# A change to a kernel

A Trainium2 kernel in Tile. Each change is traced through the code before it is run; then its result is given, and at the end why.

## The inputs

From the reference program:

~~~python
D_MODEL = 1024
BATCH = 1
SEQ = 512
DEPTH = 1
DEC_BATCH = 8
DEC_SEQ = 4
PAST_LEN = 512
PAGE_SIZE = 128
D_MIX = D_MODEL
H_ATT = 4
ATT_DQ = 64
ATT_KDIM = 2 * ATT_DQ
ATT_DV = D_MIX // 2 // H_ATT
H_ML = 4
ML_DH = D_MIX // 2 // H_ML
FFN_DIM = 2816
NUM_BUCKETS = 32
MAX_DISTANCE = 128
Q_BLOCK = 128
MLSTM_CHUNK = 64
EPS = 1e-6
D_IN = H_ATT * (2 * ATT_KDIM + ATT_DV) + 4 * H_ML * ML_DH + 2 * H_ML
kernel_name = 'hymba_diffattn_mlstm_macaron_step'
_drawn_inputs = setup_inputs
def setup_inputs(seed: int = 0) -> dict:
    key = jax.random.key(seed)
    ks = jax.random.split(key, 24)
    n_pages = PAST_LEN // PAGE_SIZE
    n_used = DEC_BATCH * n_pages
    n_phys = n_used + n_used // 4
    def nrm(k, shape, s):
        return jax.random.normal(k, shape, jnp.float32) * s
    x_prompt = nrm(ks[0], (BATCH, SEQ, D_MODEL), 1.0)
    x_sample = nrm(ks[1], (DEC_BATCH, DEC_SEQ, D_MODEL), 1.0)
    cache_k = nrm(ks[2], (DEPTH, n_phys, PAGE_SIZE, H_ATT, ATT_KDIM), 1.0)
    cache_v = nrm(ks[3], (DEPTH, n_phys, PAGE_SIZE, H_ATT, ATT_DV), 1.0)
    state_C = nrm(ks[4], (DEPTH, DEC_BATCH, H_ML, ML_DH, ML_DH), 0.1)
    state_n = nrm(ks[5], (DEPTH, DEC_BATCH, H_ML, ML_DH), 0.1)
    state_m = nrm(ks[6], (DEPTH, DEC_BATCH, H_ML), 1.0)
    page_table = jax.random.permutation(ks[7], n_phys)[:n_used].reshape(DEC_BATCH, n_pages).astype(jnp.int32)
    rel_bias = nrm(ks[8], (NUM_BUCKETS, H_ATT), 0.5)
    norm_gains = 1.0 + nrm(ks[9], (DEPTH, 6, D_MODEL), 0.05)
    ffn_w_gate = nrm(ks[10], (DEPTH, 2, D_MODEL, FFN_DIM), D_MODEL ** -0.5)
    ffn_w_up = nrm(ks[11], (DEPTH, 2, D_MODEL, FFN_DIM), D_MODEL ** -0.5)
    ffn_w_down = nrm(ks[12], (DEPTH, 2, FFN_DIM, D_MODEL), FFN_DIM ** -0.5)
    w_in = nrm(ks[13], (DEPTH, D_MODEL, D_IN), D_MODEL ** -0.5)
    b_i = nrm(ks[14], (DEPTH, 1, H_ML), 0.1)
    b_f = jnp.linspace(3.0, 6.0, H_ML, dtype=jnp.float32)[None, None, :] + nrm(ks[15], (DEPTH, 1, H_ML), 0.1)
    b_gates = jnp.concatenate([b_i, b_f], axis=1)
    lam_q = nrm(ks[16], (DEPTH, 2, ATT_DQ), 0.1)
    lam_k = nrm(ks[17], (DEPTH, 2, ATT_DQ), 0.1)
    attn_norm = 1.0 + nrm(ks[18], (DEPTH, ATT_DV), 0.05)
    mlstm_norm = 1.0 + nrm(ks[19], (DEPTH, ML_DH), 0.05)
    w_out = nrm(ks[20], (DEPTH, D_MIX, D_MODEL), D_MIX ** -0.5)
    return {'x_prompt': x_prompt, 'x_sample': x_sample, 'cache_k': cache_k, 'cache_v': cache_v,
            'state_C': state_C, 'state_n': state_n, 'state_m': state_m, 'page_table': page_table,
            'rel_bias': rel_bias, 'norm_gains': norm_gains, 'ffn_w_gate': ffn_w_gate, 'ffn_w_up': ffn_w_up,
            'ffn_w_down': ffn_w_down, 'w_in': w_in, 'b_gates': b_gates, 'lam_q': lam_q, 'lam_k': lam_k,
            'attn_norm': attn_norm, 'mlstm_norm': mlstm_norm, 'w_out': w_out}
def setup_inputs(seed=0):
    import zlib
    import numpy as np
    out = dict(_drawn_inputs(seed))
    spreads = {}
    factors = {'lam_q': 8.0, 'lam_k': 15.978, 'mlstm_norm': 2.971, 'attn_norm': 3.76}
    for name, (base, spread) in spreads.items():
        noise = np.random.default_rng([zlib.crc32(name.encode()), seed]).standard_normal(out[name].shape)
        drawn = base * np.exp(spread * noise) if base else spread * noise
        out[name] = __import__('jax').numpy.asarray(drawn.astype(out[name].dtype))
    for name, factor in factors.items():
        out[name] = (out[name] * factor).astype(out[name].dtype)
    return out
~~~

## The kernel

This version passes the check below. Parts that the changes do not touch are left out, as marked.

~~~python
import math
from contextlib import ExitStack
import numpy as np
import concourse.bass as bass
import concourse.tile as tile
from concourse import mybir
from concourse.bass import IndirectOffsetOnAxis
F32 = mybir.dt.float32
F32R = mybir.dt.float32r
I32 = mybir.dt.int32
AF = mybir.ActivationFunctionType
ALU = mybir.AluOpType
AX = mybir.AxisListType
PSUM = bass.MemoryType.PSUM
D = 1024
SEQ = 512
NB = 8
NT = 4
NS = NB * NT
T = SEQ + NS
HA = T // 2
HB = T - HA
BLOCKS = tuple(tuple((c + t, min(128, HA - t)) for t in range(0, HA, 128)) for c in (0, HA))
# ... lines 24 to 28 left out
DQ = 64
FFN = 2816
KT = D // 128
KF = FFN // 128
BAND = slice(128 - NS, 128)
WK = 4
PLAIN = 4
KEEP = 16
# ... lines 37 to 43 stand in the diff
WARM = 15
SETUP = ("t00 t01 t02 t03 t04 h00 h01 a00 h02 w00 a01 t05 h03 a02 t06 t07 m04 h04 w04 w10 d03 h05 h06 a05 m14 "
         "w14 h07 d04 a06 m04 a07 w20 w24 m14 m23 q0 q0 q0 q0 t10 t11 h10 d10 q0 m21 t12 h11 d11 q0 "
         "q1 m21 t13 h12 d12 q0 q1 m21 t14 h13 d13 q0 q1 m21 t15 h14 d14 q1 m21 t16 h15 d15 q1 t17 h16 d16 q1 "
         "h17 d17 q1 s01")
NQ = 2
AHEAD = 3
NBK = 32
# ... lines 52 to 62 left out
class _Pack:
    def __init__(self):
        self.cols = {}
        self.parts = []
        self.w = 0
    def add(self, name, a):
        a = np.asarray(a, np.float32)
        self.cols[name] = (self.w, a.shape[0], a.shape[1])
        self.parts.append((self.w, a))
# ... lines 72 to 118 left out
class _Side:
    def __init__(self):
        self.queues = {}
        self.active = {}
        self.width = {}
# ... lines 124 to 127 left out
    def add(self, name, gen):
        self.queues[name].append(gen)
    def step(self, *names):
        for name in names or self.queues:
            q, act = self.queues[name], self.active[name]
            while q and len(act) < self.width[name]:
                act.append(q.pop(0))
            for g in list(act):
                if next(g, StopIteration) is StopIteration:
                    act.remove(g)
# ... lines 138 to 143 left out
def _take(gen, n):
    for _ in range(n):
        next(gen)
def _run(*gens):
    while gens:
        gens = [g for g in gens if next(g, StopIteration) is not StopIteration]
class _Halves:
    def __init__(self, *tiles):
        self.tiles = tiles
    def __getitem__(self, key):
        p, k, *c = key
        if isinstance(k, slice):
            a, b = k.indices(KT)[:2]
            assert a // WK == (b - 1) // WK
            k, i = slice(a % WK, a % WK + b - a), a // WK
# ... lines 159 to 164 stand in the diff
        self.nc = tc.nc
        self.i = ins
        self.o = outs
        self.ctx = ctx
        self.cb, self.cm, self.cs = _constants()
    def cols(self, half):
        return slice(0, HA) if half == 0 else slice(HA, T)
    def hw(self, half):
        return HA if half == 0 else HB
    def load_raw(self, src, cols):
        nk = src.shape[1]
        t = self.raw.tile([128, 8, 256], F32, name="raw")
        self.nc.sync.dma_start(out=t[:, 0:nk, 0:cols], in_=src)
        return t
    def split(self, raw, nk, c0, pool=None, step=WK, into=None, r0=0):
        wh, wl = into or self.w_tiles(pool)
        w = []
        for k0 in range(0, nk, step):
            n = min(step, nk - k0)
            r = slice(r0 + k0, r0 + k0 + n)
            self.parts(raw[:, k0:k0 + n, c0:c0 + 128], wh[:, r], wl[:, r])
            w += [(wh[:, k, :], wl[:, k, :]) for k in range(r.start, r.stop)]
        return w
    def parts(self, src, high, low):
        self.nc.scalar.copy(out=high, in_=src)
        self.nc.vector.tensor_tensor(out=low, in0=src, in1=high.bitcast(F32), op=ALU.subtract)
    def w_tiles(self, pool=None):
        return [(pool or self.wt).tile([128, KT, 128], F32R, name=name) for name in ("wh", "wl")]
    def mm3(self, ps, w, xh, xl, k0, first, last):
        nc = self.nc
        for k, (wh, wl) in enumerate(w):
# ... lines 196 to 204 left out
    def acc_tile(self, half):
        return self.acc.tile([128, 512], F32, name="acc")[:, 0:self.hw(half)]
    def smp_tile(self, half):
        return self.smp.tile([128, 512], F32, name="smp")[:, 0:self.hw(half)]
    def ps_tile(self):
        return self.aux.tile([128, 512], F32, name="aux")
# ... lines 211 to 218 left out
        ps = self.ps_tile()
        self.nc.tensor.matmul(ps[:, 0:n], lhsT=self.ones, rhs=ss, start=True, stop=True)
        self.rstd_act(ps[:, 0:n], D, out)
    def h_tiles(self, half, ffn=False):
# ... lines 223 to 225 left out
    def h_high(self, half, k, gi, hh, xk=None):
        xk = self.X[:, k, self.cols(half)] if xk is None else xk
        self.nc.scalar.activation(out=hh[:, k, :], in_=xk, func=AF.Copy, scale=self.gain[:, gi * KT + k:gi * KT + k + 1])
    def h_low(self, half, k, gi, hh, hl, xk=None):
# ... lines 230 to 232 left out
    def h_sums(self, hs, half, adder=None):
# ... lines 234 to 236 left out
        for k in range(KT):
            if k == 0:
                sq = ss
            elif adder and half:
                sq = self.tmp.tile([128, HA], F32, name="sqe", bufs=4)[:, 0:n]
            else:
                sq = self.tmp.tile([128, HA], F32, name="sq", bufs=3)[:, 0:n]
            nc.scalar.activation(out=sq, in_=self.X[:, k, self.cols(half)], func=AF.Square)
            if k:
                eng = adder if adder and (half == 0 or k < 5) else nc.vector
# ... lines 247 to 261 left out
    def post_evac(self, ps, m, half, gi, first, add=False, minus=False):
# ... lines 263 to 269 left out
        sq = ss if first else self.tmp.tile([128, HA], F32, name="sqe", bufs=4)[:, 0:self.hw(half)]
# ... lines 271 to 299 left out
    def ffn_views(self, li):
        return [self.i[n][0, li].rearrange("(k p) m -> p k m", p=128)
                for n in ("ffn_w_gate", "ffn_w_up", "ffn_w_down")]
    def ffn_first(self, li, between=None, lead=None):
        raws = lead or [self.raw.tile([128, 8, 256], F32, name="raw") for _ in range(2)]
        for sub in range(2):
            cs = slice(sub * 128, sub * 128 + 128)
            n = WK if sub == 0 and between else KT
            for k0 in range(0, KT, n):
                for t, w in zip(raws, self.ffn_views(li)):
                    if lead is not None and sub == k0 == 0 and t is raws[0]:
                        continue
                    self.nc.sync.dma_start(out=t[:, k0:k0 + n, cs], in_=w[:, k0:k0 + n, cs])
                    if between and sub and t is raws[0]:
                        between()
        return raws
    def ffn_weights(self, li, first=None, skip=0):
        wg, wu, _ = self.ffn_views(li)
        for mc in range(PLAIN // 2):
            cs = slice(mc * 256, mc * 256 + 256)
            if mc == 0:
                rg, ru = first or self.ffn_first(li)
            else:
                rg = self.load_raw(wg[:, :, cs], 256)
                ru = self.h8.tile([128, 8, 256], F32, name="h8")
                self.nc.sync.dma_start(out=ru, in_=wu[:, :, cs])
            for sub in range(2):
                for r in (rg, ru):
                    if skip:
                        skip -= 1
# ... lines 330 to 355 stand in the diff
        def less(out, x, y):
            nc.vector.tensor_tensor(out=out, in0=x, in1=y, op=ALU.subtract)
        def neither(out, x, y):
            nc.vector.scalar_tensor_tensor(out=out, in0=x, scalar=-1.0, in1=y, op0=ALU.mult, op1=ALU.subtract)
        for p in order:
            for i, (n11, n12, n21, n22) in enumerate(ns):
                if p == 5:
                    less(n11, n11, n12)
                elif p == 6:
                    neither(n11, n22, n11)
                elif p == 7:
                    less(n12, n22, n12)
                elif p == 4:
                    neither(n21, n21, n11)
                pool, name = places[p][i]
                x = pool.tile([128, 2, WK, HALF], F32R, name=name)
                t[p].append(x)
                self.parts({1: n11, 5: n11, 6: n11, 2: n21, 7: n12, 3: n22, 4: n21}[p], x[:, 0], x[:, 1])
                yield
    def seven(self, ps, p, w, cs=slice(0, 128), first=False, last=False):
        nc = self.nc
        wh, wl = w
        n = WK * len(self.t[p])
        for k in range(n):
            high, low = (self.t[p][k // WK][:, a, k % WK, :] for a in range(2))
            st = first and k == 0
            sp = last and k == n - 1
            nc.tensor.matmul(ps, lhsT=wh[:, k, cs], rhs=high, start=st, stop=False, skip_group_check=True)
# ... lines 384 to 448 stand in the diff
        gen, ready = ws
        def weight():
            return ready.pop(0) if ready else next(gen)
        with ExitStack() as ctx:
# ... lines 453 to 459 stand in the diff
                nc.vector.tensor_tensor(out=sg, in0=pg, in1=self.rs(hs, half), op=ALU.mult)
                if early:
                    t = self.tmp.tile([128, HA], F32, name="sqe", bufs=4)[:, 0:n]
                    nc.scalar.activation(out=t, in_=sg, func=AF.Exp, scale=-1.0)
                    nc.scalar.activation(out=t, in_=t, func=AF.Ln, bias=1.0)
                    nc.scalar.activation(out=t, in_=t, func=AF.Exp, scale=-1.0)
                    nc.vector.tensor_tensor(out=sg, in0=sg, in1=t, op=ALU.mult)
                else:
                    nc.scalar.activation(out=sg, in_=sg, func=AF.Silu)
                sgs[m, half] = sg
            def upper_out(pu, m, half):
                sg = sgs.pop((m, half))
                uu = self.tmp.tile([128, HA], F32, name="sqe", bufs=4)[:, 0:self.hw(half)]
                nc.vector.tensor_tensor(out=uu, in0=pu, in1=self.rs(hs, half), op=ALU.mult)
                nc.vector.tensor_tensor(out=uu, in0=uu, in1=sg, op=ALU.mult)
                nc.gpsimd.dma_start(out=spill[:, m, self.cols(half)], in_=uu)
# ... lines 476 to 490 left out
            if not lead:
                first = [self.mmh(p, x, hs, 0) for p, x in zip((pg, pu, pn), w)]
                _run(first[0])
                next(before)
                for g in first[1:]:
                    _run(g)
                self.rs(hs, 0)
            ps = [self.acc_tile(1), self.acc_tile(1), self.ps_tile()[:, 0:HB]]
            second = [self.mmh(p, x, hs, 1) for p, x in zip(ps, w)]
            for k in range(WK):
                if k == 1 and not lead:
                    lead_out()
                for g in second:
                    next(g)
# ... lines 505 to 512 left out
            pn = self.ps_tile()[:, 0:HA]
            self.rs(hs, 1)
            _run(self.mmh(pn, w, hs, 0))
            gate_out(ps[0], 0, 1)
            upper_out(ps[1], 0, 1)
            gate_out(ps[2], 1, 1)
            upper_out(pn, 1, 0)
            upper(1, 1, w)
            if lead:
                _run(lead)
            xd = tc.dram_tile([128, KT, T], F32, name="x_ffn%d" % li)
# ... lines 524 to 585 stand in the diff
        places = {1: (t, t), 5: (h8, h8), 6: (t, h8), 2: (h8, t), 7: (t, t), 4: (h8, h8), 3: (t, t)}
        halves = [slice(0, HALF), slice(HALF, T)]
        quarters = [tuple(ns[2 * a + i][:, :, c] for a in range(2) for c in halves) for i in range(2)]
        making = self.factors(places, quarters, (1, 5, 6, 2, 7, 4, 3))
        def rows_of(a, j, up, n=KH):
            c = 512 * up + 256 * j
            return wd[:, a * KH:a * KH + n, c:c + 256]
        def raw(a, up, n=KH, pool=None):
            ts = []
            for j in range(2):
                x = pool(j) if pool else self.raw.tile([128, 8, 256], F32, name="raw")
                nc.sync.dma_start(out=x[:, 0:n], in_=rows_of(a, j, up, n))
                ts.append(x)
            return ts
        def more(ts, j, a, up):
            nc.gpsimd.dma_start(out=ts[j], in_=rows_of(a, j, up), accum_op=ALU.add)
        def parted(ts, i, n=KH):
            w = self.w_tiles()
            self.parts(ts[i // 2][:, 0:n, i % 2 * 128:i % 2 * 128 + 128], *(x[:, 0:n] for x in w))
            return w
        def plain(ps, w, half, k0, n, first, last):
            sl = halves[half]
            wh, wl = w
            for k in range(k0, k0 + n):
                h, low = (x[:, sl] for x in rows[KEEP + k])
                nc.tensor.matmul(ps, lhsT=wh[:, k, :], rhs=h, start=first and k == k0, stop=False, skip_group_check=True)
                nc.tensor.matmul(ps, lhsT=wh[:, k, :], rhs=low, start=False, stop=False, skip_group_check=True)
                self.last_mm = nc.tensor.matmul(ps, lhsT=wl[:, k, :], rhs=h, start=False,
                                                stop=last and k == k0 + n - 1, skip_group_check=True).ins
        u = raw(2, 1, OWN)
        g0 = raw(0, 0, KH, lambda j: self.x_tile(j, (128, KH, 256)))
        sums = raw(0, 1, KH, lambda j: late.tile([128, KH, 256], F32, name="late%d" % li))
        for j in range(2):
            more(sums, j, 1, 1)
        lead = [(i, 1, [0, 1]) for i in range(4)] + [(i, 0, [0]) for i in range(4)]
        held = []
# ... lines 622 to 628 stand in the diff
                u = raw(2, 0, OWN)
# ... lines 630 to 636 stand in the diff
            if i < 2 and up:
                _take(making, 2)
        close()
        g1 = raw(1, 0)
        a = []
        left = {5: sums, 1: g0, 6: sums, 2: g1, 7: g0}
        for p in DOWN:
            if p == 7:
                u1 = raw(1, 1)
                left[4] = u1
            for i in range(4):
                w = parted(left[p], i)
                if p == 1:
                    a.append(self.acc_tile(0) if i < 3 else self.smp_tile(0))
                ps = self.ps_tile()[:, 0:HALF] if p in (5, 2) else a[i]
                if i % 2 and p in (5, 6):
                    more(sums, i // 2, p - 5, 0)
                if i % 2 and p == 6:
                    more(g0, i // 2, 0, 1)
                self.seven(ps, p, w, first=p in (5, 1, 2), last=p in (5, 2, 4))
                m0, m1 = y[0][:, i, :], y[1][:, i, :]
                if p == 5:
                    nc.scalar.copy(out=m1, in_=ps)
                    x = y[1][:, 4 + i, :]
                    nc.vector.tensor_tensor(out=x, in0=ps, in1=x, op=ALU.add)
                elif p == 1:
                    nc.vector.tensor_tensor(out=m0, in0=ps, in1=m0, op=ALU.add)
                elif p == 6:
# ... lines 665 to 678 left out
        u = raw(2, 0, OWN, None if li else lambda j: self.ha.tile([128, OWN, 256], F32, name="ha"))
# ... lines 680 to 688 left out
    def next_h(self, gi, weights, take):
        hs = [None, None]
        ws = (weights, [])
        def steps():
# ... lines 693 to 704 left out
    def memory(self):
        nc, tc, ec = self.nc, self.tc, self.ctx.enter_context
        self.per = ec(tc.tile_pool(name="per", bufs=1))
        self.h8 = ec(tc.tile_pool(name="h8", bufs=4))
        self.raw = ec(tc.tile_pool(name="raw", bufs=2))
        self.wt = ec(tc.tile_pool(name="wt", bufs=3))
        self.tmp = ec(tc.tile_pool(name="tmp", bufs=2))
        self.rp = ec(tc.tile_pool(name="rp", bufs=1))
        self.acc = ec(tc.tile_pool(name="accp", bufs=3, space=PSUM))
        self.aux = ec(tc.tile_pool(name="auxp", bufs=3, space=PSUM))
        self.smp = ec(tc.tile_pool(name="smpp", bufs=2, space=PSUM))
        per = self.per
        self.xp = ec(tc.tile_pool(name="xp", bufs=1))
        self.X = _Halves(self.x_tile(0), self.x_tile(1))
        self.base = per.tile([128, self.cb.w], F32, name="base")
        self.ident = self.base[:, 0:128]
        self.gain = per.tile([128, 48], F32, name="gain")
        self.minus = per.tile([128, 48], F32, name="minus")
# ... lines 723 to 726 left out
    def x_tile(self, i, shape=(128, WK, T), dtype=F32):
        return self.xp.tile(list(shape), dtype, name="X%d" % i)
    def setup(self):
# ... lines 730 to 733 left out
        xp = self.i["x_prompt"][0]
# ... lines 735 to 741 left out
        raws = [self.raw.tile([128, 8, 256], F32, name="raw") for _ in range(2)]
# ... lines 743 to 754 left out
        first = self.ffn_first(0, second, raws)
        gp = self.smp.tile([128, 512], F32, name="smp")
        for _ in range(WARM):
# ... lines 758 to 761 left out
        for gi in (1, 5):
# ... lines 763 to 774 left out
        def parts(half, k):
            hh, hl = hs[half][:2]
            self.h_high(half, k, 0, hh, xps[half, k])
            self.h_low(half, k, 0, hh, hl, xps[half, k])
        def copy(half, k, f):
            f(out=self.X[:, k, self.cols(half)], in_=xps.pop((half, k)))
# ... lines 781 to 784 left out
        ps = self.acc_tile(0), self.smp_tile(0), self.smp_tile(0)
        products = [self.mmh(*a, hs, 0) for a in zip(ps, w)]
        parted = {}
        def split(a, k0):
            if a not in parted:
                parted[a] = self.w_tiles()
            w[a].extend(self.split(first[a % 2][:, k0:], WK, a // 2 * 128, into=parted[a], r0=k0))
        def step(a, n):
            _take(products[a], n)
        jobs = {"t": turn, "h": parts, "w": split, "m": step, "s": sums, "q": lambda a: next(squares[a]),
# ... lines 795 to 811 left out
        ps = self.ps_tile()
# ... lines 813 to 819 left out
    def mix_consts(self, mp, gk):
# ... lines 821 to 844 left out
        rows = gk.tile([128, 2], I32, name="rows")
        nc.vector.tensor_copy(out=rows, in_=scv("rows"))
# ... lines 847 to 860 left out
        ps = self.ps_tile()
# ... lines 862 to 882 left out
    def gate_weights(self):
        nc = self.nc
        win = self.i["w_in"][0].rearrange("(k p) m -> p k m", p=128)
        raw = self.rp.tile([128, 8, 8], F32, name="raw_gates")
        nc.sync.dma_start(out=raw, in_=win[:, :, 28 * 128:28 * 128 + 8])
        w = []
        wh = self.wt.tile([128, KT, 128], F32R, name="wh")
        for k0 in range(0, KT, WK):
# ... lines 891 to 901 left out
        for k, (high, both) in enumerate(w):
# ... lines 903 to 910 left out
    def gates(self, mp, gk, ig, lf):
# ... lines 912 to 972 left out
        for _ in range(6):
            yield
        ps = self.ps_tile()
# ... lines 976 to 991 left out
        rows = ex[:, 2].rearrange("a h t -> a (h t)")
# ... lines 993 to 998 left out
        ps = self.ps_tile()
# ... lines 1000 to 1011 left out
        nc.scalar.copy(out=self.ds, in_=ds)
# ... lines 1013 to 1018 left out
        ps = self.ps_tile()
# ... lines 1020 to 1026 left out
        ps = self.acc_tile(half)
# ... lines 1028 to 1037 left out
        for half in range(2):
# ... lines 1039 to 1042 left out
        ps = self.ps_tile()
        for b in range(4):
            nc.tensor.transpose(ps[:, b * 128:b * 128 + 128], src[:, b * 128:b * 128 + 128], self.ident)
        nc.scalar.copy(out=dst, in_=ps.rearrange("p (b d) -> p b d", b=4))
    def head_out(self, y, rows, which):
        nc = self.nc
        ps = self.ps_tile()
# ... lines 1050 to 1074 left out
    def key_parts(self, k):
        nc = self.nc
        self.ks = [self.pg.tile([128, 528], F32R, name="cs", bufs=2)[:, 0:SEQ] for _ in range(2)]
        for c, kc in enumerate(self.ks):
            own, other = self.comp(c)
            nc.scalar.copy(out=kc[own], in_=k[own, 0:SEQ])
            nc.vector.tensor_tensor(out=kc[other], in0=k[own, 0:SEQ], in1=kc[own].bitcast(F32), op=ALU.subtract)
    def query_parts(self, q):
        nc = self.nc
        self.qt = qt = self.pg.tile([128, 4, 128], F32R, name="vb", bufs=1)
        for c in range(2):
            own, other = self.comp(c)
# ... lines 1087 to 1128 left out
        ps = self.ps_tile()
# ... lines 1130 to 1132 left out
        nc.scalar.copy(out=aT[:, 0:n], in_=ps[:, 0:n])
# ... lines 1134 to 1156 left out
        ahead = [page(0, 4 * g + j, pg) for g, pg, j in todo[:AHEAD]]
        dm = self.mcv("dmask")
        for g in range(2):
            lg = self.smp.tile([128, 512], F32, name="smp")
# ... lines 1161 to 1173 left out
                        ps = self.smp.tile([128, 512], F32, name="smp")
# ... lines 1175 to 1188 left out
                    ps = self.smp.tile([128, 512], F32, name="smp")
# ... lines 1190 to 1197 left out
            ln = self.smp.tile([128, 512], F32, name="smp")
# ... lines 1199 to 1216 left out
            s2 = self.pg.tile([128, 128], F32, name="s2", bufs=1)
            nc.vector.tensor_scalar(out=s2, in0=self.mcv("sel2"), scalar1=z[:, 2:3], scalar2=None, op0=ALU.mult)
            yield
            ps = self.smp.tile([128, 512], F32, name="smp")
# ... lines 1221 to 1225 left out
            ps2 = self.smp.tile([128, 512], F32, name="smp")
# ... lines 1227 to 1231 left out
            po = self.smp.tile([128, 512], F32, name="smp")
# ... lines 1233 to 1255 left out
            ps = self.smp.tile([128, 512], F32, name="smp")
# ... lines 1257 to 1294 left out
        ps = self.ps_tile()
# ... lines 1296 to 1304 left out
        last = None
# ... lines 1306 to 1352 left out
        ahead = [next(self.states), next(self.states)]
        ps = self.ps_tile()
        sm = self.sm.rearrange("p a h t -> p (a h t)")
        last = [sm[:, a * 128 + 32 * h - 96:a * 128 + 32 * h + 32] for a in (1, 2)]
# ... lines 1357 to 1380 left out
        ns = self.ps_tile()
# ... lines 1382 to 1404 left out
        ps = self.ps_tile()
# ... lines 1406 to 1415 left out
        ps = self.ps_tile()
# ... lines 1417 to 1428 left out
        ps = self.acc_tile(half)
# ... lines 1430 to 1444 left out
    def mix(self, hs, ws, gpost, finish, before):
# ... lines 1446 to 1449 left out
        xd = tc.dram_tile([128, KT, T], F32, name="x_keep")
# ... lines 1451 to 1460 left out
        with ExitStack() as ctx:
# ... lines 1462 to 1489 left out
                    low = self.tmp.tile([128, HA], F32, name="sqe", bufs=4)[0:36, 0:self.hw(half)]
# ... lines 1491 to 1517 left out
            self.pg = ec(tc.tile_pool(name="pg", bufs=2))
# ... lines 1519 to 1572 left out
            def gated(c0, c1):
                for h in range(H):
                    y = self.X[:, H + h, c0:c1]
                    nc.vector.tensor_tensor(out=y, in0=y, in1=og[h][:, c0:c1], op=ALU.mult)
# ... lines 1577 to 1615 left out
        self.ha = self.ctx.enter_context(tc.tile_pool(name="ha1", bufs=4))
        with tc.tile_pool(name="wt2", bufs=KT - KEPT) as pool:
# ... lines 1618 to 1632 left out
        xt = [self.ha.tile([128, 2, D], F32, name="ha") for _ in range(3)]
        few = HA - 256
        spots = (BLOCKS[0], ((HA, few), (HA + few, 128), (HA + few + 128, 128)))
        blocks = [[(t0, n, xt[2][0:n, half, :] if n < 128 else xt[half][:, (t0 - half * HA) // 128, :])
                   for t0, n in spots[half]] for half in range(2)]
        def plain(t0, n, x, kk):
            ps = self.ps_tile()
            for k in range(4):
                nc.tensor.transpose(ps[0:n, k * 128:k * 128 + 128], self.X[:, kk * 4 + k, t0:t0 + n], self.ident)
            nc.scalar.copy(out=x[0:n, kk * 512:kk * 512 + 512], in_=ps[0:n, :])
# ... lines 1643 to 1649 left out
                ps = self.smp.tile([128, 512], F32, name="smp")
            elif i == 2 and kk == last // 4:
                ps = self.acc.tile([128, 512], F32, name="acc")
# ... lines 1653 to 1676 left out
        small = self.ha.tile([128, 2, D], F32, name="ha")[:, 0, :]
# ... lines 1678 to 1692 left out
        sums = self.acc.tile([128, 512], F32, name="acc")[:, 0:3]
        for i, (t0, n, _) in enumerate(blocks[1]):
# ... lines 1695 to 1697 left out
        last = 3
# ... lines 1699 to 1714 left out
            self.ha = ctx.enter_context(self.tc.tile_pool(name="ha0", bufs=4))
# ... lines 1716 to 1720 left out
        rest = self.mix(hs2, ws2, 3, fin4, fin)
# ... lines 1722 to 1732 left out
def kernel(**inputs):
# ... lines 1734 to 1736 left out
    arrays, ins, outs = {}, {}, {}
# ... lines 1738 to 1742 left out
        ins[name] = nc.dram_tensor(f"in_{name}_dram", a.shape, mybir.dt.from_np(a.dtype), kind="ExternalInput").ap()
    for i, (name, shape) in enumerate(_OUTS):
        outs[name] = nc.dram_tensor(f"out_{i}_dram", shape, F32, kind="ExternalOutput").ap()
# ... lines 1746 to 1750 left out
~~~

## The check

Each version is built for the chip and then run in the instruction-level simulator with its race detector on. The run must end, and the outputs must be finite and agree with the reference within bounds. A version can fail by a data race, a semaphore race, a deadlock, NaN or inf, wrong values, a read of memory that it has not written, or a refusal by the build. The simulator fills memory that was never written with NaN and refuses most reads of bytes that still belong to an earlier tile. Tile gives a tile its slot at its first write; tiles of one tag take their slots in the order in which the code first writes them, while other ready work may be reordered; a deadlock over slots is found when the kernel is built.

## Change 1, to the kernel above

~~~diff
--- before.py
+++ after.py
@@ -37,7 +37,18 @@
 OWN = KF - KEEP
 KH = KEEP // 2
 HALF = T // 2
-PRODUCTS = (1, 5, 6, 2, 7, 3, 4)
+ROWS = 3
+ORDER = (11, 5, 4, 2, 1, 16, 7, 9, 8, 19, 0, 12, 17, 18, 6, 10, 13, 3, 14, 15)
+CHAINS = ((11, 4), (5, 7, 9), (2, 16, 0), (1, 8), (19, 12, 17), (18,), (6, 13, 14), (10, 3, 15))
+RIGHT = {11: ("00", 1, "21"), 5: ("00",), 4: ("00", 1, "31"), 2: ("21",), 1: ("20", -1, "21"), 16: ("10", 1, "21"),
+         7: ("10", 1, "20"), 9: ("00", 1, "30"), 8: ("30", -1, "31"), 19: ("10",), 0: ("10", 1, "31"),
+         12: ("00", 1, "20"), 17: ("10", 1, "30"), 18: ("31",), 6: ("01", -1, "00"), 10: ("11", -1, "10"),
+         13: ("11", 1, "21"), 3: ("11", 1, "31"), 14: ("01", 1, "31"), 15: ("01", 1, "21")}
+LEFT = {11: "s3", 5: "s0", 4: "s1", 2: "s5", 1: "22", 16: "s2", 7: "12", 9: "13", 8: "23", 19: "s2", 0: "s4", 12: "02",
+        17: "03", 18: "s1", 6: "20", 10: "21", 13: "11", 3: "01", 14: "10", 15: "00"}
+SUMS = {11: ("02=02-22", "s3=00-02"), 5: ("s0=10-13", "s0=s0-s3"), 4: ("10=10-20", "s1=13-10"),
+        2: ("s2=11-12", "s5=s2+s3"), 16: ("s2=s2+22",), 7: ("12=12-22",), 19: ("s4=01-03", "s2=s4-s2"),
+        0: ("s4=21-s4",), 18: ("s1=s1+s4", "s1=23-s1"), 3: ("01=01-21",)}
 DOWN = (5, 1, 6, 2, 7, 4)
 A_STEPS = 5
 KEPT = 3
@@ -159,6 +170,11 @@
         else:
             k, i = k % WK, k // WK
         return self.tiles[i][(p, k, *c)]
+class _Pair:
+    def __init__(self, *tiles):
+        self.tiles = tiles
+    def one(self, a):
+        return self.tiles[a] if len(self.tiles) == 2 else self.tiles[0][:, a * HALF:a * HALF + HALF]
 class _Builder:
     def __init__(self, tc, ins, outs, ctx):
         self.tc = tc
@@ -330,26 +346,43 @@
                     else:
                         yield self.split(r, KT, sub * 128, step=KT)
     def u_tiles(self, li, ctx):
-        return ctx.enter_context(self.tc.tile_pool(name="u%d" % li, bufs=1))
-    def right_parts(self, gi, place, pool):
-        nc = self.nc
-        n = place[:, 0:KT]
-        def scaled(k0):
-            for k in range(k0, k0 + WK):
-                nc.vector.scalar_tensor_tensor(out=n[:, k, :], in0=self.X[:, k, :],
-                                               scalar=self.minus[:, gi * KT + k:gi * KT + k + 1], in1=self.r,
+        return ctx.enter_context(self.tc.tile_pool(name="u%d" % li, bufs=3))
+    def right_parts(self, gi, own, factors):
+        nc = self.nc
+        n = [own.tile([128, WK, T], F32, name="u") for _ in range(2)]
+        ahead = own.tile([128, 2, 2, 2, HALF], F32R, name="u")
+        def scaled(i):
+            for k in (2 * i, 2 * i + 1):
+                nc.vector.scalar_tensor_tensor(out=n[k // WK][:, k % WK, :], in0=self.X[:, k, :],
+                                               scalar=self.gain[:, gi * KT + k:gi * KT + k + 1], in1=self.r,
                                                op0=ALU.mult, op1=ALU.mult)
-        scaled(0)
-        yield
-        h8 = self.h8, "h8"
-        places = {p: [(pool, "t")] if p in (1, 5, 6) else [h8] for p in PRODUCTS}
-        quarters = [tuple(n[:, k:k + WK, c:c + HALF] for k in (0, WK) for c in (0, HALF))]
-        making = self.factors(places, quarters, PRODUCTS)
-        for _ in range(2):
-            next(making)
-            yield
-        scaled(WK)
-        yield from making
+        def block(name):
+            i, j = (int(c) for c in name)
+            return n[i // 2][:, i % 2 * 2:i % 2 * 2 + 2, j * HALF:j * HALF + HALF]
+        homes = [(factors, "t")] * 3 + [(self.h8, "h8")] * 3 + [(self.xp, "X0"), (self.xp, "X1"), (self.h8, "h8"), None]
+        self.t = {}
+        for i in (0, 2, 3, 1):
+            scaled(i)
+            yield
+        for i, p in enumerate(ORDER):
+            if i % 2 == 0:
+                home = homes[i // 2]
+                two = home[0].tile([128, 2, 2, 2, HALF], F32R, name=home[1]) if home else ahead
+            high, low = (two[:, i % 2, a] for a in range(2))
+            self.t[p] = high, low
+            x, *more = RIGHT[p]
+            x = block(x)
+            if p == 2:
+                nc.scalar.activation(out=high, in_=x, func=AF.Copy, scale=-1.0)
+                nc.vector.scalar_tensor_tensor(out=low, in0=x, scalar=-1.0, in1=high.bitcast(F32), op0=ALU.mult,
+                                               op1=ALU.subtract)
+            else:
+                if more:
+                    sign, y = more
+                    nc.gpsimd.tensor_tensor(out=low.bitcast(F32), in0=x, in1=block(y), op=ALU.add if sign > 0 else ALU.subtract)
+                    x = low.bitcast(F32)
+                self.parts(x, high, low)
+            yield
     def factors(self, places, ns, order):
         nc = self.nc
         self.t = t = {p: [] for p in order}
@@ -384,65 +417,88 @@
             nc.tensor.matmul(ps, lhsT=wh[:, k, cs], rhs=low, start=False, stop=False, skip_group_check=True)
             self.last_mm = nc.tensor.matmul(ps, lhsT=wl[:, k, cs], rhs=high, start=False, stop=sp,
                                             skip_group_check=True).ins
-    def quadrants(self, loaded, raws, small, kept, put, beside, making):
-        nc = self.nc
-        flat = self.X.tiles[0].rearrange("p k t -> p (k t)")
-        s3 = flat[:, 0:1024].rearrange("p (k m) -> p k m", k=WK)
-        space = flat[:, 1024:1024 + 2 * T].rearrange("p (a t) -> p a t", a=2)
-        C0, C1 = slice(0, HALF), slice(HALF, T)
-        def plus(out, x, y):
-            nc.vector.tensor_tensor(out=out, in0=x, in1=y, op=ALU.add)
-        for u in range(PLAIN, KF, 2):
-            (g0, g1), (u0, u1) = ((r[:, 0:WK], r[:, WK:KT]) for r in loaded)
-            if PLAIN < u < KF - 2:
-                loaded = raws(u + 2)
-            uu = kept(u) if u < KEEP else space
-            p1, p5, u2 = (small.tile([128, 2, HALF], F32, name=name) for name in ("p1", "p5", "u2"))
-            a, b = [], []
-            for p in PRODUCTS:
-                if u == PLAIN:
+    def left_sum(self, text, views):
+        out, (x, op, y) = text.split("=")[0], (text[-5:-3], text[-3], text[-2:])
+        x, y, out = views[x], views[y], views[out]
+        self.nc.gpsimd.tensor_tensor(out=out, in0=x, in1=y, op=ALU.add if op == "+" else ALU.subtract)
+    def triples(self, homes, scratch, places, load, put, making):
+        nc = self.nc
+        chain = {p: i for i, c in enumerate(CHAINS) for p in c}
+        banks = [("acc", "acc"), ("aux", "aux"), ("smp", "smp"), ("acc", "aux")]
+        def bank(name):
+            return {"acc": self.acc, "aux": self.aux, "smp": self.smp}[name].tile([128, 512], F32, name=name)[:, 0:HALF]
+        def both(out, x, y, eng=nc.vector):
+            whole = all(len(z.tiles) == 1 for z in (out, x, y))
+            for o, a, b in [[z.tiles[0] for z in (out, x, y)]] if whole else [[z.one(i) for z in (out, x, y)] for i in range(2)]:
+                eng.tensor_tensor(out=o, in0=a, in1=b, op=ALU.add)
+        count = (KF - PLAIN) // ROWS
+        load(0)
+        for i in range(count):
+            u = PLAIN + i * ROWS
+            if i + 1 < count:
+                load(i + 1)
+            views = {"%d%d" % (m, k): homes[i % 2][k][:, :, :, m * 128:m * 128 + 128] for m in range(ROWS) for k in range(4)}
+            views.update(("s%d" % j, scratch[j].rearrange("p (k a m) -> p k a m", k=2, a=2)) for j in range(6))
+            at = places(i)
+            live = {}
+            def gated(m, half, y):
+                g, x = y.one(0), y.one(1)
+                nc.scalar.activation(out=g, in_=g, func=AF.Silu)
+                put(u + m, half, g, x)
+            for s, p in enumerate(ORDER):
+                if i == 0:
                     next(making, None)
-                    if p == 5:
-                        loaded = raws(u + 2)
-                if p == 5:
-                    plus(s3, g0, u0)
-                    plus(u0, u0, u1)
-                elif p == 6:
-                    plus(u0, u0, g0)
-                elif p == 3:
-                    plus(u0, u0, g1)
-                src = {1: g0, 2: g1, 4: u1, 7: s3}.get(p, u0)
-                w = [x.rearrange("p (k a) m -> p k (a m)", a=2) for x in self.w_tiles()]
-                self.parts(src, *w)
-                for r in range(2):
-                    if p == 1:
-                        a.append(self.acc.tile([128, 512], F32, name="acc")[:, 0:HALF])
-                    elif p == 5:
-                        b.append(self.ps_tile()[:, 0:HALF])
-                    ps = b[r] if p in (5, 3) else self.smp.tile([128, 512], F32, name="smp")[:, 0:HALF] if p == 2 else a[r]
-                    self.seven(ps, p, w, slice(r * 128, r * 128 + 128), p in (1, 5, 2), p in (2, 3, 4))
-                    if p in (1, 5, 6):
-                        nc.scalar.copy(out={1: p1, 5: p5, 6: u2}[p][:, r], in_=ps)
-                    elif p == 2:
-                        x = uu[:, r, C0]
-                        plus(x, ps, p1[:, r])
-                        nc.scalar.activation(out=x, in_=x, func=AF.Silu, scale=-1.0)
-                    elif p == 7:
-                        plus(uu[:, r, C1], ps, p5[:, r])
-                    elif p == 3:
-                        x = u2[:, r]
-                        plus(x, ps, x)
-                        nc.scalar.activation(out=x, in_=x, func=AF.Silu, scale=-1.0)
-                    elif p == 4:
-                        x = uu[:, r, C0]
-                        nc.vector.tensor_tensor(out=x, in0=ps, in1=x, op=ALU.mult)
-                    if u == PLAIN:
-                        next(beside, None)
-                if p == 3:
-                    x = uu[:, :, C1]
-                    nc.vector.tensor_tensor(out=x, in0=x, in1=u2, op=ALU.mult)
-            if u >= KEEP:
-                put(u, uu)
+                for text in SUMS.get(p, ()):
+                    self.left_sum(text, views)
+                if s % 2 == 0:
+                    wh, wl = (x.rearrange("p (b k a m) -> p b k a m", b=2, k=2, a=2) for x in
+                              (y.rearrange("p k m -> p (k m)") for y in self.w_tiles()))
+                self.parts(views[LEFT[p]], wh[:, s % 2], wl[:, s % 2])
+                c = chain[p]
+                first, last = p == CHAINS[c][0], p == CHAINS[c][-1]
+                if first:
+                    live[c] = [bank(name) for name in banks[c % 4]]
+                high, low = self.t[p]
+                for a in range(2):
+                    ps = live[c][a]
+                    for k in range(2):
+                        nc.tensor.matmul(ps, lhsT=wh[:, s % 2, k, a, :], rhs=high[:, k, :], start=first and k == 0, stop=False,
+                                         skip_group_check=True)
+                        nc.tensor.matmul(ps, lhsT=wh[:, s % 2, k, a, :], rhs=low[:, k, :], start=False, stop=False,
+                                         skip_group_check=True)
+                        self.last_mm = nc.tensor.matmul(ps, lhsT=wl[:, s % 2, k, a, :], rhs=high[:, k, :], start=False,
+                                                        stop=last and k == 1, skip_group_check=True).ins
+                    name = {11: "8", 5: "10", 2: "11", 1: "1", 16: "9", 8: "20", 19: "01", 6: "21", 10: "x"}.get(p)
+                    if name:
+                        nc.scalar.copy(out=at[name].one(a), in_=ps)
+                    to = {4: ("10", "10"), 9: ("y", "8"), 0: ("01", "01"), 17: ("8", "8"), 18: ("6", "6"), 14: ("11", "11"),
+                          15: ("01", "01")}.get(p)
+                    if to:
+                        nc.vector.tensor_tensor(out=at[to[0]].one(a), in0=ps, in1=at[to[1]].one(a), op=ALU.add)
+                if p == 1:
+                    both(at["8"], at["8"], at["1"], nc.gpsimd)
+                    both(at["11"], at["11"], at["10"], nc.gpsimd)
+                elif p == 16:
+                    both(at["8"], at["8"], at["9"])
+                elif p == 9:
+                    gated(1, 0, at["y"])
+                elif p == 0:
+                    both(at["6"], at["01"], at["10"], nc.gpsimd)
+                elif p == 17:
+                    gated(0, 0, at["8"])
+                elif p == 18:
+                    both(at["20"], at["20"], at["6"])
+                    gated(2, 0, at["20"])
+                elif p == 10:
+                    both(at["21"], at["21"], at["x"], nc.gpsimd)
+                    both(at["21"], at["21"], at["6"])
+                    gated(2, 1, at["21"])
+                elif p == 14:
+                    gated(1, 1, at["11"])
+                elif p == 15:
+                    gated(0, 1, at["01"])
+                put(None, s)
+            put(None, None)
     def ffn(self, li, hs, ws, gpre, gpost, finish, before=None, u=None, lead=None, done=None):
         nc, tc = self.nc, self.tc
         wd = self.ffn_views(li)[2]
@@ -453,7 +509,7 @@
             own = u if u is not None else self.u_tiles(li, ctx)
             rows = {}
             sgs = {}
-            spill = tc.dram_tile([128, PLAIN, T], F32, name="u_keep%d" % li)
+            spill = tc.dram_tile([128, KEEP, T], F32, name="u_keep%d" % li)
             def gate_out(pg, m, half, early=False):
                 n = self.hw(half)
                 sg = self.tmp.tile([128, HA], F32, name="sq", bufs=3)[:, 0:n]
@@ -524,62 +580,103 @@
             for k in range(0, KT, WK):
                 nc.gpsimd.dma_start(out=xd[:, k:k + WK], in_=self.X[:, k:k + WK])
             factors = ctx.enter_context(tc.tile_pool(name="t%d" % li, bufs=3))
-            place = own.tile([128, 2 * OWN, T], F32, name="u")
-            making = self.right_parts(gpre, place, factors)
+            making = self.right_parts(gpre, own, factors)
             more = tc.tile_pool(name="more%d" % li, bufs=1)
             small = more.__enter__()
             views = self.ffn_views(li)
-            def raws(m):
-                if m == PLAIN:
-                    g = place[:, KT:2 * OWN].rearrange("p k t -> p (k t)")[:, 0:2048].rearrange("p (k m) -> p k m", k=KT)
-                else:
-                    g = self.raw.tile([128, 8, 256], F32, name="raw")
-                u = self.X.tiles[1].rearrange("p k t -> p (k t)")[:, 0:2048].rearrange("p (k m) -> p k m", k=KT)
-                if (m - PLAIN) % 4 == 0:
-                    u = small.tile([128, 8, 256], F32, name="rawx")
-                for r, w in zip((g, u), views):
-                    nc.sync.dma_start(out=r, in_=w[:, :, m * 128:m * 128 + 256])
-                return g, u
-            steps = 3
+            pieces = []
+            def quarter(flat):
+                return flat[:, 0:6 * 256].rearrange("p (k a m) -> p k a m", k=2, a=2)
+            def generic(pool, n, **kw):
+                pieces.append(pool.tile([128, *n], F32, **kw).rearrange("p a b -> p (a b)"))
+                return pieces[-1]
+            homes = [{}, {}]
+            scratch = []
+            def load(i):
+                if i < 2:
+                    for k in (2, 0, 3, 1):
+                        flat = (generic(small, (8, 256), name="rawx%d" % k) if k in (2, 0) else generic(self.raw, (8, 256), name="raw")) \
+                            if i == 0 else generic(self.ha, (WK, T), name="ha")
+                        homes[i][k] = quarter(flat)
+                        scratch.append(flat[:, 6 * 256:6 * 256 + 512])
+                for k in (2, 0, 3, 1):
+                    for a in range(2):
+                        c = (PLAIN + i * ROWS) * 128
+                        nc.sync.dma_start(out=homes[i % 2][k][:, :, a, :], in_=views[a][:, 2 * k:2 * k + 2, c:c + ROWS * 128])
+            def places(i):
+                if not spots:
+                    for _ in range(2):
+                        x = generic(own, (WK, T), name="u")
+                        spots.extend(x[:, j * T:j * T + T] for j in range(4))
+                names = ("8", "10", "11", "1", "9", "20", "01", "6", "y")
+                rest = iter(spots)
+                at = {}
+                for name in names:
+                    if name in ("8", "10"):
+                        flat = pieces[4 + 2 + (name == "10")][:, 6 * 256:6 * 256 + T]
+                    elif i == 0 and name in ("11", "1", "9"):
+                        t = "sq" if name == "11" else "sqe"
+                        at[name] = _Pair(*(self.tmp.tile([128, HA], F32, name=t, bufs=3 if t == "sq" else 4) for _ in range(2)))
+                        continue
+                    else:
+                        flat = next(rest)
+                    at[name] = _Pair(flat)
+                at["x"], at["21"] = at["1"], at["9"]
+                return at
+            spots = []
             jobs = [(f, m, half) for m in range(2, PLAIN) for half in range(2) for f in (gate, upper)]
-            ahead, last = 2, len(jobs) - 3
-            done, w = 0, None
-            for i, (f, m, half) in enumerate(jobs[:last]):
+            w = None
+            for i, (f, m, half) in enumerate(jobs):
                 if i % 4 == 0:
                     w = {gate: weight(), upper: weight()}
-                if i == 0:
-                    first = raws(PLAIN)
                 f(m, half, w[f])
-                upto = max(0, steps * (i + 1 - ahead) // (last - ahead))
-                for _ in range(done, upto):
-                    next(making)
-                done = upto
-            def beside():
-                for f, m, half in jobs[last:]:
-                    f(m, half, w[f])
-                    yield
-            ns = []
-            def kept(m):
-                if not ns:
-                    ns.extend(self.ha.tile([128, WK, T], F32, name="ha") for _ in range(KEEP // WK))
-                elif m == PLAIN + 2:
-                    nc.gpsimd.dma_start(out=ns[0], in_=spill)
-                return ns[m // WK][:, m % WK:m % WK + 2, :]
-            def put(m, uu):
-                i = 2 * (m - KEEP)
-                if i == 0:
-                    self.own = own.tile([128, 2 * OWN, T], F32R, name="u")
-                s = self.own[:, i:i + 4].rearrange("p (a b) t -> p a b t", a=2)
-                self.parts(uu, s[:, 0], s[:, 1])
-                rows.update({m + a: (s[:, 0, a, :], s[:, 1, a, :]) for a in range(2)})
-            self.quadrants(first, raws, small, kept, put, beside(), making)
+                if i:
+                    _take(making, 2)
+            self.own = []
+            held = []
+            def put_own(m, half, x):
+                if (m - KEEP) % 2 == 0 and half == 0 and len(self.own) <= (m - KEEP) // 2:
+                    pass
+                s = self.own[(m - KEEP) // 2][:, :, (m - KEEP) % 2, self.cols(half)]
+                self.parts(x, s[:, 0], s[:, 1])
+            def put(m, half, g=None, x=None):
+                if m is None:
+                    if half is None or not held and len(self.own) == 3:
+                        return
+                    if held_from and half in (2, 4, 6) and len(self.own) < 3:
+                        self.own.append(factors.tile([128, 2, 2, T], F32R, name="t"))
+                        k = len(self.own) - 1
+                        for a in range(2):
+                            rows[KEEP + 2 * k + a] = self.own[k][:, 0, a, :], self.own[k][:, 1, a, :]
+                        for item in [h for h in held if (h[0] - KEEP) // 2 == k]:
+                            held.remove(item)
+                            put_own(*item)
+                    return
+                if m < KEEP:
+                    nc.vector.tensor_tensor(out=x, in0=x, in1=g, op=ALU.mult)
+                    nc.sync.dma_start(out=spill[:, m, self.cols(half)], in_=x)
+                elif m < KEEP + ROWS:
+                    n = len(held)
+                    z = self.tmp.tile([128, HA], F32, name="sqe", bufs=4) if n < 4 else self.tmp.tile([128, HA], F32, name="sq", bufs=3)
+                    nc.vector.tensor_tensor(out=z, in0=x, in1=g, op=ALU.mult)
+                    held.append((m, half, z))
+                    if n == 2 * ROWS - 1:
+                        held_from.append(True)
+                else:
+                    nc.vector.tensor_tensor(out=x, in0=x, in1=g, op=ALU.mult)
+                    put_own(m, half, x)
+            held_from = []
+            self.triples(homes, scratch, places, load, put, making)
             more.__exit__(None, None, None)
-            self.down(li, ns, rows, factors, ctx.enter_context(tc.tile_pool(name="late%d" % li, bufs=2)), xd, gpost,
+            ns = [self.ha.tile([128, WK, T], F32, name="ha") for _ in range(KEEP // WK)]
+            for i, x in enumerate(ns):
+                nc.gpsimd.dma_start(out=x, in_=spill[:, WK * i:WK * i + WK])
+            self.down(li, ns, rows, own, ctx.enter_context(tc.tile_pool(name="late%d" % li, bufs=2)), xd, gpost,
                       finish)
     def down(self, li, ns, rows, factors, late, xd, gpost, finish):
         nc, tc = self.nc, self.tc
         wd = self.ffn_views(li)[2]
-        t, h8 = (factors, "t"), (self.h8, "h8")
+        t, h8 = (factors, "u"), (self.h8, "h8")
         self.table()
         self.post_tiles(self.h8, "h8")
         y = self.yt
@@ -622,7 +719,7 @@
         def close():
             i, up, hs, w, ps = held.pop(0)
             for half, p in zip(hs, ps):
-                plain(p, w, half, OWN - 2, 2, False, True)
+                plain(p, w, half, OWN - ROWS, ROWS, False, True)
                 nc.scalar.activation(out=y[half][:, 4 * up + i, :], in_=p, func=AF.Copy, scale=-1.0 if up else 1.0)
         for i, up, hs in lead:
             if i == 0 and not up:
@@ -630,7 +727,7 @@
             w = parted(u, i, OWN)
             ps = [self.ps_tile()[:, 0:HALF] if (i + half) % 2 else self.acc_tile(0) for half in hs]
             for half, p in zip(hs, ps):
-                plain(p, w, half, 0, OWN - 2, True, False)
+                plain(p, w, half, 0, OWN - ROWS, True, False)
             held.append((i, up, hs, w, ps))
             if len(held) > 1:
                 close()
~~~

### Trace

1. Hunks in order.
- Constants: `PRODUCTS` goes; `ROWS=3`, `ORDER`, `CHAINS`, `RIGHT`, `LEFT`, `SUMS` come in.
- `_Pair`: one `[128,T]` view or two half tiles.
- `u_tiles`: tag `u` gets `bufs=3`. `right_parts`: tiles `n`, `ahead`, and ten factor homes in tags `t`, `h8`, `X0`, `X1`, `u`; GpSimd adds write `low.bitcast(F32)`.
- `triples` replaces `quadrants`: GpSimd left sums, PSUM chains in `acc`, `aux`, `smp`, `put`.
- `spill` grows to `KEEP` rows.
- `ffn`: `load`, `places`, `put`, tags `rawx`, `raw`, `ha`, `sq`, `sqe`, `t`; `ns` is reloaded from `spill`.
- `down`: tag `u` replaces `t`; `OWN - ROWS` replaces `OWN - 2`.

2. Numbers. T=544, HA=HB=HALF=272, KF=22, OWN=6, count=(22-4)//3=6, u=4,7,10,13,16,19. `quarter` takes 1536 floats and views them as k=2, a=2, m=384=ROWS*128. Scratch is [1536:2048], which fits the 2048-float `raw` tiles. `pieces[6]` and `pieces[7]` are the `ha` tiles (2176 floats) for k=3 and k=1; [1536:2080] fits. These overlap scratch[6] and scratch[7], but `range(6)` uses only s0 to s5, so nothing collides.

3. Steps of `making`. There are 4 `scaled` yields and 20 product yields. `jobs` has 8 entries, and `_take(making, 2)` for i=1..7 takes 14: four scalings and products s=0..9. In `triples` trip 0, step s makes product s+10, so `self.t[p]` exists before each use.

4. Factor homes. Pairs 0-2 go to `t` (3 slots), pairs 3-5 and 8 to `h8` (4 slots), pairs 6-7 to `X0`/`X1`, pair 9 to `ahead`. Do the `h8` tiles wait on `hs`? Products s=6..9 are written after jobs 5 to 7 and can wait only on earlier users of tag `h8`, such as `ru` in `ffn_weights`. Those users do not depend on the factors, so no cycle forms. `X0`/`X1` are released after `scaled` and the `xd` DMA. The allocation in `h_tiles` is left out.

5. Tag `u`, 3 slots: n[0], n[1], `ahead`, then two spot tiles from `places(0)`. `ahead` is first written for product s=18, made at trip step 8. In trip 0, names 11, 1 and 9 use `tmp`, so the first spot write is `at["y"]` (`spots[3]`) at p=9, s=8. `next(making)` at s=8 writes `ahead` first, taking slot 3. The first spot tile needs n[0] or n[1] released. The last readers are p=14 (blocks 01, 31) at step 8 and p=15 (01, 21) at step 9. The step-9 GpSimd add, ScalarE copy and VectorE subtract come later in code than the `y` write, but they depend only on `n` and `ahead`, and ready work may be reordered. So the slot frees without a cycle. From trip 1, nine names minus 8 and 10 take seven of eight spots, and the second spot tile takes the other freed slot.

6. PSUM. Chains in order use acc/acc, aux/aux, smp/smp, acc/aux, then repeat.
- s0: c0 takes 2 acc. s1: c1 takes 2 aux. s2: c0 ends. s3: c2 takes 2 smp. s4: c3 takes acc and aux, so aux holds 3 of 3.
- c1 ends at s7, c3 at s8. s9: c4 takes 2 acc. c2 ends at s11, c4 at s12.
- s13: c5 on aux opens and ends. s14: c6 on smp. s15: c7 on acc and aux. All end by s19.
Counts stay within 3/3/2, one tile per bank. The Trainium skill, "PSUM — Partial Sum Buffer", allows a synchronised read of a partial sum mid-group; the copies at p=11, 5, 2 and 16 are such reads, ordered by Tile.

7. Held rows. Trip 4 (u=16) gates rows 17, 16, 18, 18, 17, 16: six `z` tiles, four in `sqe` (4 slots) and two in `sq` (3 slots). `held_from` is set at s=19. In trip 5, `own` tiles take `t` slots at s=2, 4, 6; pairs 0, 1, 2 are last read at s=1, 3, 5. own[0] holds rows 16-17. own[1] holds row 18 now and row 19 later. own[2] has no held item and is first written at p=9 (row 20, s=7 by index check below). No other `sqe` request occurs in trips 1-5, so nothing blocks.

8. Correction of indices: ORDER gives s6=7, s7=9, s8=8. So p=9 is s=7, not s=8 as in step 5. The `y` write at s=7 comes before `ahead` is written (made at step 8). The first spot tile then takes slot 3, and `ahead` must wait for n[0] or n[1] to be released.

9. Can `ahead` get a slot? Its first write is product s=18, p=14: `nc.gpsimd.tensor_tensor(out=low.bitcast(F32), in0=x, in1=block(y))` with `RIGHT[14]=("01",1,"31")`. Block 01 lies in n[0] and block 31 in n[1], so this instruction reads both. Product p=15 ("01"+"21") also writes `ahead` and reads both. Neither n tile is released until these have run, and they need the slot. The third slot holds the spot tile, which stays in use through trip 5, and trip 0 needs `self.t[14]` from `ahead` at s=18.

10. Does an earlier write give `ahead` its slot first? `ahead = own.tile(...)` is only the call; the slot comes at the first write. The yield count fixes the timing: 14 yields before `triples`, and trip step s runs product 10+s, so s=18 runs at step 8. At step 7 the line `out=at[to[0]].one(a)` with `9: ("y","8")` writes first. In trip 0 `rest` hands out 20→spots[0], 01→[1], 6→[2], y→[3], all in the first spot tile. Tiles of one tag are first written in code order: n[0], n[1], spot tile, `ahead`. The scheduler may not swap the last two, so the cycle holds: `ahead` waits for a `u` slot, n[0] and n[1] wait for the writer of `ahead`, and the spot tile waits for products that read `ahead`.

11. Remaining places. GpSimd operands are all SBUF. `parts(x, high, low)` runs in place on `low` after the copy, ordered by Tile. The write through `low.bitcast(F32)` into an F32R tile is followed by a VectorE write as F32R; the Trainium skill does not say whether the build objects. Space per partition: `u` goes from 12×2176=26112 B to 3×8704=26112 B. `more` goes from 8192+3×2176=14720 B to 16384 B; the total cannot be formed from the printed lines. The `spill` rows 0-3 come from `upper_out` and rows 4-15 from `put`. In `down`, rows 16-18 are used first and rows 19-21 at `close`.

12. Weighing. The slot cycle on tag `u` (steps 8-10) follows from printed lines on every schedule and should be found at build, before any run. A refusal for space or for the F32R write is only possible. An algebra error in the 20 products would show later. The forecast is a deadlock.

Verdict before the run: it deadlocks (chance of passing: 6 in 100).

### Result

The version deadlocked.

~~~text
DeadlockException: Deadlock detected!
Tile raw_3371 (needed by I-3372, InstDMACopy from kernel.py::694) is waiting for a slot of tag 'raw' (without tag= or offset=, a tile's tag is its name) of pool 'raw' (bufs=2); all of that tag's slots are held by raw_899, raw_900.
Tile X0_3375 (needed by I-3376, InstDMACopy from kernel.py::694) is waiting for a slot of tag 'X0' (without tag= or offset=, a tile's tag is its name) of pool 'xp' (bufs=1); all of that tag's slots are held by X0_978.
Tile X1_3377 (needed by I-3378, InstDMACopy from kernel.py::694) is waiting for a slot of tag 'X1' (without tag= or offset=, a tile's tag is its name) of pool 'xp' (bufs=1); all of that tag's slots are held by X1_1024.
Tile ha_3355 (needed by I-3359, InstDMACopy from kernel.py::673) is waiting for a slot of tag 'ha' (without tag= or offset=, a tile's tag is its name) of pool 'ha0' (bufs=4); all of that tag's slots are held by ha_909, ha_910, ha_911, ha_912.
Tile u_677 (needed by I-1117, InstTensorTensor from kernel.py::382) is waiting for a slot of tag 'u' (without tag= or offset=, a tile's tag is its name) of pool 'u0' (bufs=3); all of that tag's slots are held by u_675, u_676, u_921.
Tile wh_1487 (needed by I-1489, InstTensorCopy from kernel.py::205) is waiting for a slot of tag 'wh' (without tag= or offset=, a tile's tag is its name) of pool 'wt' (bufs=3); all of that tag's slots are held by wh_1316, wh_1408, wh_1446.
Tile smp_1430 (needed by I-1432, InstMatmult from kernel.py::465) is waiting for a slot of tag 'smp' (without tag= or offset=, a tile's tag is its name) of pool 'smpp' (bufs=2); all of that tag's slots are held by smp_1244, smp_1245.
Tile aux_1451 (needed by I-1459, InstMatmult from kernel.py::465) is waiting for a slot of tag 'aux' (without tag= or offset=, a tile's tag is its name) of pool 'auxp' (bufs=3); all of that tag's slots are held by aux_1263, aux_1390, aux_1391.
[cut]
~~~

## Trying a fix

Step 10 found it: `u_677` is `ahead`, `u_675` and `u_676` are `n`, and `u_921` is the first spot tile, written before I-1117. A repair must write `ahead` before the spot; removing `if i:` takes 16 yields, so product 18 moves to step 6.

~~~diff
--- before.py
+++ after.py
@@ -631,6 +631,5 @@
                     w = {gate: weight(), upper: weight()}
                 f(m, half, w[f])
-                if i:
-                    _take(making, 2)
+                _take(making, 2)
             self.own = []
             held = []
~~~

Products 18 and 19 are now made at steps 6 and 7, both before the write of `y` at step 7. `ahead` takes the third `u` slot, both `n` tiles are then free, and the two spot tiles follow. The 24 yields are 16 plus 8, so no take overruns. Earlier `h8` writes wait only on jobs that need no factor. The F32 write into F32R bytes and left-out lines remain the risks. Chance of passing: 70 in 100.

The patched version was refused by the build.

~~~text
DOES NOT COMPILE: [INTERNAL_ERROR] [NCC_INLA001] Unhandled exception with message: === BIR verification failed ===
Reason: Instruction output is consumed by FP32r matmult I-948 but is not rounded to FP32r
Instruction: I-715
Opcode: TensorTensor
Instruction Source: (TensorTensor: I-715)Source Kernel "kernel:"File "kernel.py",line 382
Output index: 0
Argument AP:
Access Pattern: [[2176,128],[1,544]]
Offset: 544
Memory Location: {t_714}@SB<0,185440>(128x8704)#Internal DebugInfo: <t_714||[128, 2, 2, 2, 272]>
[cut]
~~~

### A second try, on top of the first

The slot cycle no longer shows; a fault that it hid does, and the message is cut. The build refuses I-715, a TensorTensor at `kernel.py` line 382, the GpSimd add in `right_parts`. Its output starts at element 544 of `t_714` and has 544 elements: `two[:, 0, 1]`, the `low` of a first product in its tile. The add writes plain F32 there through `low.bitcast(F32)`, and matmul I-948 reads that tile as FP32r. The later rounded write of `low` does not satisfy the build. Writing the sum as F32R would round it before `parts` can form the residue. A repair must supply an F32 place outside the factor tile. Tag `sq` has three slots of 272 columns, and trip 0 holds two for "11", so one sum per `k` fits without new space.

~~~diff
--- before.py
+++ after.py
@@ -380,7 +380,12 @@
                 if more:
                     sign, y = more
-                    nc.gpsimd.tensor_tensor(out=low.bitcast(F32), in0=x, in1=block(y), op=ALU.add if sign > 0 else ALU.subtract)
-                    x = low.bitcast(F32)
-                self.parts(x, high, low)
+                    y = block(y)
+                    for k in range(2):
+                        z = self.tmp.tile([128, HA], F32, name="sq", bufs=3)
+                        nc.gpsimd.tensor_tensor(out=z, in0=x[:, k, :], in1=y[:, k, :],
+                                                op=ALU.add if sign > 0 else ALU.subtract)
+                        self.parts(z, high[:, k, :], low[:, k, :])
+                else:
+                    self.parts(x, high, low)
             yield
     def factors(self, places, ns, order):
~~~

Every write of a factor tile is now an F32R output, and the sum stays full F32 until `parts` splits it. The new risk is slots of `sq`: a gate tile waits behind sums in code order, but the matmuls that free the factor homes need no `sq` slot. In trip 0 one slot remains for the last sums. The 20 products recombine correctly by hand, so a left-out line or another build refusal is the main doubt. Chance of passing: 73 in 100.

The patched version passed the check.

The check passes with both patches in, so no slot cycle or unrounded factor write remains; the patched version was not run on a chip. Both faults are cured and the change keeps its 20 products, but the sums now compete with the gate tiles for the three `sq` slots. At steps 4 to 7 of trip 0 the last sums share the one `sq` slot that "11" leaves, half a block at a time. The first try's "must" is too strong: a fourth `u` slot would also break the cycle, if there is room for it. What the tries say of `h8` and `sq` rests on the left-out lines of `h_tiles`, `gate` and `upper`.

## Why change 1 failed

Two rules decide. The check's: a tile gets its slot at its first write, in code order within a tag. Before the change tag `u` had `bufs=1` and, in the printed lines, two tiles: `place`, and `self.own`, which `put` first writes for row 16, after the last use of `place`. The build's: each computed write into a tile that an FP32r matmul reads must be rounded to FP32r, even one that is overwritten later. Before the change `right_parts` went through `factors`, which forms its sums in the F32 views of `n` and writes factor tiles only by `parts`.

On a chip. The build stops while the instructions are being ordered, so no program exists and nothing reaches a chip.

The trace in hindsight. Steps 8 to 10 decided the first fault and hold. Step 5 was false: "p=9, s=8" is s=7, and "the slot frees without a cycle" is wrong; step 8 corrected the index and steps 8 to 10 the conclusion. Step 6 miscounted: chain c2 ends at p=0, which is s=10, not s=11; the bank counts still hold. Step 4's `h8` closure rested on the left-out `h_tiles`, and its count was loose: products 6 to 9 are made after jobs 6 and 7. Step 11 touched the second fault, the write through `low.bitcast(F32)`, but left it as a doubt, and step 12 called it "only possible"; the build refused it once the cycle was gone. The other doubts, space and the algebra of the 20 products, did not come true: the patched version passed with the coefficients, the PSUM chains and the held-row lines unchanged.

To carry over. When a change puts more tiles in one pool tag than it has `bufs`, list them in order of first write, stepping any generator by its real yield count, and check that at least one tile then holding a slot can be released without the instruction that first writes the extra tile. Then check that each computed write into bytes that an FP32r matmul reads is itself an F32R output, even one that is overwritten later.
